# Taking the one-lot delay out of the expert stream: where the scalar engine builds diagonals and the tensor engine sums expert values

A Trainium2 kernel in raw Bass, reviewed for correctness before it was run.

## The reference

~~~python
import jax, jax.numpy as jnp
from jax import lax
import numpy as np
D_MODEL = 1024
BATCH = 1
SEQ = 1024
DEPTH = 1
DEC_BATCH = 1
DEC_SEQ = 32
PAST_LEN = 1024
CHUNK = 64
N_META = 16
HEAD_DIM = 64
FOX_HEADS = 8
SB_HEADS = 8
FOX_WIDTH = FOX_HEADS * HEAD_DIM
SB_WIDTH = SB_HEADS * HEAD_DIM
Q_BLOCK = 128
NORM_EPS = 1e-6
MASK_VALUE = -1e30
PEER_HEADS = 8
PEER_N_KEYS = 128
PEER_N_EXPERTS = PEER_N_KEYS * PEER_N_KEYS
PEER_DK = 256
PEER_HALF = PEER_DK // 2
PEER_TOPK = 16
PEER_BLOCK = 256
IN_SIZES = (FOX_WIDTH, FOX_WIDTH, FOX_WIDTH, FOX_HEADS, SB_WIDTH, SB_WIDTH, SB_WIDTH, D_MODEL, D_MODEL)
IN_WIDTH = sum(IN_SIZES)
SPLIT_POINTS = tuple(int(s) for s in np.cumsum(IN_SIZES)[:-1])
kernel_name = "gated_fox_stickbreak_peer_stream_step"
def rms_norm(x, g):
    xf = x.astype(jnp.float32)
    y = xf * lax.rsqrt(jnp.mean(xf * xf, axis=-1, keepdims=True) + NORM_EPS)
    return (y * g.astype(jnp.float32)).astype(x.dtype)
def sweep_query_blocks(block_fn, q_arrays, q_pos):
    lq = q_pos.shape[0]
    blk = min(Q_BLOCK, lq)
    nb = -(-lq // blk)
    pad = nb * blk - lq
    def to_blocks(a):
        a = jnp.pad(a, [(0, 0), (0, pad)] + [(0, 0)] * (a.ndim - 2))
        a = a.reshape(a.shape[0], nb, blk, *a.shape[2:])
        return jnp.moveaxis(a, 1, 0)
    blocks = tuple(to_blocks(a) for a in q_arrays)
    pos = jnp.pad(q_pos, (0, pad), constant_values=-1).reshape(nb, blk)
    out = lax.map(lambda args: block_fn(args[0], *args[1]), (pos, blocks))
    out = jnp.moveaxis(out, 0, 1)
    return out.reshape(out.shape[0], nb * blk, *out.shape[3:])[:, :lq]
def fox_attention(q, c_q, k, v, c_k, q_pos, k_pos):
    scale = HEAD_DIM ** -0.5
    ck_t = jnp.transpose(c_k, (0, 2, 1))
    def block(qpos, qb, cqb):
        s = jnp.einsum('bqhd,bkhd->bhqk', qb, k).astype(jnp.float32) * scale
        s = s + (jnp.transpose(cqb, (0, 2, 1))[..., None] - ck_t[:, :, None, :])
        valid = k_pos[None, :] <= qpos[:, None]
        p = jax.nn.softmax(jnp.where(valid, s, MASK_VALUE), axis=-1)
        return jnp.einsum('bhqk,bkhd->bqhd', p.astype(v.dtype), v)
    return sweep_query_blocks(block, (q, c_q), q_pos)
def stick_breaking_attention(q, k, v, q_pos, k_pos):
    scale = HEAD_DIM ** -0.5
    def block(qpos, qb):
        z = jnp.einsum('bqhd,bkhd->bhqk', qb, k).astype(jnp.float32) * scale
        valid = k_pos[None, :] < qpos[:, None]
        m = jnp.where(valid, jax.nn.log_sigmoid(-z), 0.0)
        tail = lax.cumsum(m, axis=3, reverse=True) - m
        a = jnp.where(valid, jnp.exp(jax.nn.log_sigmoid(z) + tail), 0.0)
        return jnp.einsum('bhqk,bkhd->bqhd', a.astype(v.dtype), v)
    return sweep_query_blocks(block, (q,), q_pos)
def token_mixers(n, fox_k_past, fox_v_past, fox_logf_past, sb_k_past, sb_v_past,
                 w_in, b_forget, fox_q_norm, fox_k_norm, w_o_fox, w_o_sb, w_out):
    bsz, lq, _ = n.shape
    past = fox_k_past.shape[1]
    proj = n @ w_in
    fq, fk, fv, ff, sq, sk, sv, ga, gb = jnp.split(proj, SPLIT_POINTS, axis=-1)
    heads = lambda t, h: t.reshape(bsz, lq, h, HEAD_DIM)
    fq = rms_norm(heads(fq, FOX_HEADS), fox_q_norm)
    fk = rms_norm(heads(fk, FOX_HEADS), fox_k_norm)
    fv = heads(fv, FOX_HEADS)
    logf = jax.nn.log_sigmoid((ff + b_forget).astype(jnp.float32))
    sq, sk, sv = heads(sq, SB_HEADS), heads(sk, SB_HEADS), heads(sv, SB_HEADS)
    q_pos = past + jnp.arange(lq, dtype=jnp.int32)
    k_pos = jnp.arange(past + lq, dtype=jnp.int32)
    fk_all = jnp.concatenate([fox_k_past.astype(fk.dtype), fk], axis=1)
    fv_all = jnp.concatenate([fox_v_past.astype(fv.dtype), fv], axis=1)
    c = jnp.cumsum(jnp.concatenate([fox_logf_past.astype(jnp.float32), logf], axis=1), axis=1)
    sk_all = jnp.concatenate([sb_k_past.astype(sk.dtype), sk], axis=1)
    sv_all = jnp.concatenate([sb_v_past.astype(sv.dtype), sv], axis=1)
    o_fox = fox_attention(fq, c[:, past:], fk_all, fv_all, c, q_pos, k_pos)
    o_sb = stick_breaking_attention(sq, sk_all, sv_all, q_pos, k_pos)
    y_fox = o_fox.reshape(bsz, lq, FOX_WIDTH) @ w_o_fox
    y_sb = o_sb.reshape(bsz, lq, SB_WIDTH) @ w_o_sb
    merged = jax.nn.sigmoid(ga) * y_fox + jax.nn.sigmoid(gb) * y_sb
    return merged @ w_out, (fk, fv, logf, sk, sv)
def peer_ffn(n, w_peer_q, sub_keys_1, sub_keys_2, expert_u, expert_v):
    shape = n.shape
    x = n.reshape(-1, D_MODEL)
    t = x.shape[0]
    blk = min(PEER_BLOCK, t)
    nb = -(-t // blk)
    xb = jnp.pad(x, ((0, nb * blk - t), (0, 0))).reshape(nb, blk, D_MODEL)
    def block(xt):
        q = (xt @ w_peer_q).reshape(blk, PEER_HEADS, 2, PEER_HALF)
        s1 = jnp.einsum('thc,nc->thn', q[:, :, 0], sub_keys_1).astype(jnp.float32)
        s2 = jnp.einsum('thc,nc->thn', q[:, :, 1], sub_keys_2).astype(jnp.float32)
        v1, i1 = lax.top_k(s1, PEER_TOPK)
        v2, i2 = lax.top_k(s2, PEER_TOPK)
        cand = (v1[..., :, None] + v2[..., None, :]).reshape(blk, PEER_HEADS, PEER_TOPK * PEER_TOPK)
        sc, ci = lax.top_k(cand, PEER_TOPK)
        e1 = jnp.take_along_axis(i1, ci // PEER_TOPK, axis=-1)
        e2 = jnp.take_along_axis(i2, ci % PEER_TOPK, axis=-1)
        eidx = e1 * PEER_N_KEYS + e2
        g = jax.nn.softmax(sc, axis=-1)
        act = jax.nn.gelu(jnp.einsum('thkd,td->thk', expert_u[eidx], xt), approximate=False)
        w = (g * act.astype(jnp.float32)).astype(expert_v.dtype)
        return jnp.einsum('thk,thkd->td', w, expert_v[eidx])
    out = lax.map(block, xb).reshape(nb * blk, D_MODEL)[:t]
    return out.reshape(shape).astype(n.dtype)
def layer_forward(x, fox_k_past, fox_v_past, fox_logf_past, sb_k_past, sb_v_past,
                  norm_mix, w_in, b_forget, fox_q_norm, fox_k_norm, w_o_fox, w_o_sb, w_out,
                  norm_ffn, w_peer_q, sub_keys_1, sub_keys_2, expert_u, expert_v):
    y, rows = token_mixers(rms_norm(x, norm_mix), fox_k_past, fox_v_past, fox_logf_past,
                           sb_k_past, sb_v_past, w_in, b_forget, fox_q_norm, fox_k_norm,
                           w_o_fox, w_o_sb, w_out)
    h = x + y
    out = h + peer_ffn(rms_norm(h, norm_ffn), w_peer_q, sub_keys_1, sub_keys_2, expert_u, expert_v)
    return out, rows
def run_stack(x, past_of_layer, weights):
    rows = []
    for layer in range(DEPTH):
        x, r = layer_forward(x, *past_of_layer(layer), *(p[layer] for p in weights))
        rows.append(r)
    new_rows = tuple(jnp.stack(list(col), axis=0) for col in zip(*rows))
    return x, new_rows
def setup_inputs(seed: int = 0) -> dict:
    key = jax.random.key(seed)
    ks = jax.random.split(key, 24)
    nrm = lambda k, shape, s=1.0: jax.random.normal(k, shape, jnp.float32) * s
    cache_len = N_META + PAST_LEN
    return {
        "x_prompt": nrm(ks[0], (BATCH, SEQ, D_MODEL)),
        "x_sample": nrm(ks[1], (DEC_BATCH, DEC_SEQ, D_MODEL)),
        "cache_fox_k": nrm(ks[2], (DEPTH, DEC_BATCH, cache_len, FOX_HEADS, HEAD_DIM)),
        "cache_fox_v": nrm(ks[3], (DEPTH, DEC_BATCH, cache_len, FOX_HEADS, HEAD_DIM)),
        "cache_fox_logf": jax.nn.log_sigmoid(2.0 + nrm(ks[4], (DEPTH, DEC_BATCH, cache_len, FOX_HEADS), 0.5)),
        "cache_sb_k": nrm(ks[5], (DEPTH, DEC_BATCH, cache_len, SB_HEADS, HEAD_DIM)),
        "cache_sb_v": nrm(ks[6], (DEPTH, DEC_BATCH, cache_len, SB_HEADS, HEAD_DIM)),
        "meta_tokens": nrm(ks[7], (N_META, D_MODEL)),
        "norm_mix": 1.0 + nrm(ks[8], (DEPTH, D_MODEL), 0.02),
        "w_in": nrm(ks[9], (DEPTH, D_MODEL, IN_WIDTH), D_MODEL ** -0.5),
        "b_forget": 2.0 + nrm(ks[10], (DEPTH, FOX_HEADS), 0.1),
        "fox_q_norm": 1.0 + nrm(ks[11], (DEPTH, HEAD_DIM), 0.02),
        "fox_k_norm": 1.0 + nrm(ks[12], (DEPTH, HEAD_DIM), 0.02),
        "w_o_fox": nrm(ks[13], (DEPTH, FOX_WIDTH, D_MODEL), FOX_WIDTH ** -0.5),
        "w_o_sb": nrm(ks[14], (DEPTH, SB_WIDTH, D_MODEL), SB_WIDTH ** -0.5),
        "w_out": nrm(ks[15], (DEPTH, D_MODEL, D_MODEL), D_MODEL ** -0.5),
        "norm_ffn": 1.0 + nrm(ks[16], (DEPTH, D_MODEL), 0.02),
        "w_peer_q": nrm(ks[17], (DEPTH, D_MODEL, PEER_HEADS * PEER_DK), D_MODEL ** -0.5),
        "peer_sub_keys_1": nrm(ks[18], (DEPTH, PEER_N_KEYS, PEER_HALF), PEER_HALF ** -0.5),
        "peer_sub_keys_2": nrm(ks[19], (DEPTH, PEER_N_KEYS, PEER_HALF), PEER_HALF ** -0.5),
        "expert_u": nrm(ks[20], (DEPTH, PEER_N_EXPERTS, D_MODEL), D_MODEL ** -0.5),
        "expert_v": nrm(ks[21], (DEPTH, PEER_N_EXPERTS, D_MODEL), PEER_HEADS ** -0.5),
    }
def reference(x_prompt, x_sample, cache_fox_k, cache_fox_v, cache_fox_logf, cache_sb_k, cache_sb_v,
              meta_tokens, norm_mix, w_in, b_forget, fox_q_norm, fox_k_norm, w_o_fox, w_o_sb, w_out,
              norm_ffn, w_peer_q, peer_sub_keys_1, peer_sub_keys_2, expert_u, expert_v):
    weights = (norm_mix, w_in, b_forget, fox_q_norm, fox_k_norm, w_o_fox, w_o_sb, w_out,
               norm_ffn, w_peer_q, peer_sub_keys_1, peer_sub_keys_2, expert_u, expert_v)
    bsz = x_prompt.shape[0]
    dt = x_prompt.dtype
    meta = jnp.broadcast_to(meta_tokens.astype(dt)[None], (bsz, N_META, D_MODEL))
    x_full = jnp.concatenate([meta, x_prompt], axis=1)
    empty_fox = jnp.zeros((bsz, 0, FOX_HEADS, HEAD_DIM), dt)
    empty_logf = jnp.zeros((bsz, 0, FOX_HEADS), jnp.float32)
    empty_sb = jnp.zeros((bsz, 0, SB_HEADS, HEAD_DIM), dt)
    prompt_past = lambda layer: (empty_fox, empty_fox, empty_logf, empty_sb, empty_sb)
    y_full, (fk_p, fv_p, fl_p, sk_p, sv_p) = run_stack(x_full, prompt_past, weights)
    y_prompt = y_full[:, N_META:]
    sample_past = lambda layer: (cache_fox_k[layer], cache_fox_v[layer], cache_fox_logf[layer],
                                 cache_sb_k[layer], cache_sb_v[layer])
    y_sample, (fk_s, fv_s, fl_s, sk_s, sv_s) = run_stack(x_sample, sample_past, weights)
    return (y_prompt, y_sample, fk_p, fv_p, fl_p, sk_p, sv_p, fk_s, fv_s, fl_s, sk_s, sv_s)
_drawn_inputs = setup_inputs
def setup_inputs(seed=0):
    import zlib
    import numpy as np
    out = dict(_drawn_inputs(seed))
    spreads = {}
    factors = {'cache_fox_logf': 74.27,
     'norm_mix': 2.693,
     'fox_q_norm': 5.33,
     'fox_k_norm': 3.129,
     'norm_ffn': 4.852}
    for name, (base, spread) in spreads.items():
        noise = np.random.default_rng([zlib.crc32(name.encode()), seed]).standard_normal(out[name].shape)
        drawn = base * np.exp(spread * noise) if base else spread * noise
        out[name] = __import__('jax').numpy.asarray(drawn.astype(out[name].dtype))
    for name, factor in factors.items():
        out[name] = (out[name] * factor).astype(out[name].dtype)
    return out
~~~

## The kernel before

This version passed the check below.

Parts that the change does not touch are left out, as marked.

~~~python
from contextlib import ExitStack
import concourse.bass as bass
from concourse import mybir
F32 = mybir.dt.float32
F32R = mybir.dt.float32r
BF16 = mybir.dt.bfloat16
U32 = mybir.dt.uint32
ALU = mybir.AluOpType
ACT = mybir.ActivationFunctionType
AX = mybir.AxisListType
P = 128
D = 1024
KD = D // P
HEADS = 8
DH = 64
WID = HEADS * DH
META = 16
NP = META + 1024
NS = 32
PAST = META + 1024
KS = PAST + NS
T = NP + NS
TILES = -(-T // P)
LAST = T - (TILES - 1) * P
EPS = 1e-6
MASK = -1e30
KINDS = 2
BANK = 512
START = 1
NK = 128
TOPK = 16
PAIRS = HEADS // 2
PW = 2 * DH
LOT = 4
NU = 9
ND = 4
LOTS = NK // LOT
WAVES = (((0,),), ((1, 2),), ((3, 4),), ((5, 6),), ((7,), (8,)))
CHUNKS = 16
NW = 3
CW = 4 * BANK
# ... lines 42 to 65 left out
def project(nc, io, dram, keep, consts):
    cq = keep["cq"]
    ident = consts["ident"]
    CH = 10
    NST, NPS = 4, 4
    with ExitStack() as ctx:
        sb = lambda n, s, d=F32: ctx.enter_context(nc.sbuf_tensor(n, s, d))
        sem = lambda n: ctx.enter_context(nc.semaphore(n))
# ... lines 74 to 94 left out
        ps = [ctx.enter_context(nc.psum_tensor(f"ps{i}", [P, BANK], F32)) for i in range(NPS)]
        pt = [ctx.enter_context(nc.psum_tensor(f"pt{i}", [P, BANK], F32)) for i in range(2)]
        pf = ctx.enter_context(nc.psum_tensor("pf", [P, BANK], F32))
        pc = ctx.enter_context(nc.psum_tensor("pc", [P, BANK], F32))
# ... lines 99 to 130 left out
        QK = (0, 1, 3, 4)
# ... lines 132 to 370 left out
class Plan:
    def __init__(self):
# ... lines 373 to 411 left out
        self.tiles = [sum(subs, ()) for subs in WAVES]
        self.lots = {}
        for g in range(1, len(WAVES)):
            steps = [("attend", g, s) for s in range(self.end[g] - self.first[g])]
            steps += [("merge", g, s) for s in range(len(merge_steps(self.tiles[g])))]
            first, count = self.tiles[g - 1][0] * LOTS, len(self.tiles[g - 1]) * LOTS
            for i, step in enumerate(steps):
                self.lots[step] = range(first + i * count // len(steps), first + (i + 1) * count // len(steps))
        self.rest = range(self.tiles[-1][0] * LOTS, ALL_SLOTS // LOT)
    def on_dve(self, k):
        j = k % NK
# ... lines 423 to 432 left out
EXPERT_PARTS = 5
ALL_SLOTS = (TILES - 1) * NK + NK // 4
# ... lines 435 to 438 left out
def stream(nc, io, dram, keep, consts):
# ... lines 440 to 445 left out
    with ExitStack() as ctx:
        sb = lambda n, s, d=F32: ctx.enter_context(nc.sbuf_tensor(n, s, d))
        sem = lambda n: ctx.enter_context(nc.semaphore(n))
# ... lines 449 to 494 left out
        qh = [carve(2, 2 * P) for _ in range(2)]
        rest = [carve(4, NK) for _ in range(2)]
        top = [carve(2, HEADS, TOPK) for _ in range(2)]
        idx = [carve(2, HEADS, TOPK).bitcast(U32) for _ in range(2)]
# ... lines 499 to 508 left out
        pv = ctx.enter_context(nc.psum_tensor("pv", [P, D], F32))
        pb = ctx.enter_context(nc.psum_tensor("pb", [P, 6, BANK], F32))
# ... lines 511 to 570 left out
        with nc.Block() as block:
# ... lines 572 to 684 left out
            def _(pe):
# ... lines 686 to 688 left out
                    diag_at = w - r
                    half = slice(hh * DH, (hh + 1) * DH)
                    pe.wait_ge(pair_in[pair % 2], plan.pair_loaded[pair])
                    for m, c0, c1 in plan.pieces[n]:
                        if m >= 3:
                            kind, count = plan.taken[m - 3]
                            pe.wait_ge(piece_taken[kind], count)
                        masked = c1 > diag_at
                        mm = nc.tensor.matmul(pb[0:r, m % 3, 0:c1 - c0], qt[k][pair % 2][half, tj * P:tj * P + r],
                                              kt[k][pair % 2][half, c0:c1], start=True, stop=not masked)
                        if masked:
                            m0 = max(diag_at, c0)
                            mm = nc.tensor.matmul(pb[0:r, m % 3, m0 - c0:c1 - c0], ident_b[:, 0:r],
                                                  masks[:, k, m0 - diag_at:c1 - diag_at], start=False, stop=True)
                        mm.then_inc(scored, 1)
                def turn(n, group):
                    g, pair, cki, hp, hh, t, ti, tj, k = plan.units[n]
                    r = query_rows(t)
                    i, blocks = plan.turns[n][group]
                    if group == 0:
                        pe.wait_ge(probs, n + 1)
                    if i >= 2:
                        pe.wait_ge(turned_out, i - 1)
                    for j, (slot, c0, w) in enumerate(blocks):
                        mm = nc.tensor.transpose(pb[0:w, 3 + i % 2, j * P:j * P + r], prob[k][plan.kind_no[n] % 2][0:r, c0:c0 + w],
                                                 ident[0:r, 0:r])
                    mm.then_inc(turned, 1)
                def values(n):
                    g, pair, cki, hp, hh, t, ti, tj, k = plan.units[n]
                    r = query_rows(t)
                    pe.wait_ge(turned_out, plan.turns[n][-1][0] + 1)
                    if n:
                        pe.wait_ge(o_out, n)
                    blocks = key_blocks(t)
                    for j, (slot, c0, w) in enumerate(blocks):
                        mm = nc.tensor.matmul(po[0:r], probt[n % 2][0:w, slot, 0:r],
                                              vt[k][pair % 2][0:w, slot, hh * DH:(hh + 1) * DH],
                                              start=j == 0, stop=j == len(blocks) - 1)
                    mm.then_inc(summed_up, 1)
                def background(b):
                    t = tile_of(b * LOT)
                    for k in range(b * LOT, (b + 1) * LOT):
                        if plan.on_dve(k):
                            continue
                        n = pe_slots[k]
                        first, last = pe_slots[t * NK], pe_slots[slots_to(t)] - 1
                        if n == first and t:
                            pe.wait_ge(ended, t)
                        pe.wait_ge(uv_in[k % NU], 16 * (k // NU + 1))
                        pe.wait_ge(diag_made, n + 1)
                        for c in range(2):
                            mm = nc.tensor.matmul(pv[:, c * BANK:(c + 1) * BANK], diag[n % ND][:],
                                                  uv[k % NU][:, 1, c * BANK:(c + 1) * BANK], start=n == first, stop=n == last)
                        mm.then_inc(valued, 1)
                def fold():
                    pe.wait_ge(sel_made, 1)
                    pe.wait_ge(closed, TILES)
                    for c in range(2):
                        mm = nc.tensor.matmul(pb[0:NS, c, :], sel[:], held[(TILES - 1) % 2][:, c * BANK:(c + 1) * BANK], start=True, stop=True)
                    mm.then_inc(folded, 1)
                def beside(step):
                    for b in plan.lots.get(step, ()):
                        if b:
                            background(b - 1)
                def attend(g):
                    n0, units = plan.first[g], plan.end[g] - plan.first[g]
                    for s in range(-2, units + 2):
                        if 2 <= s:
                            values(n0 + s - 2)
                        turns = len(plan.turns[n0 + s - 1]) if 0 < s <= units else 0
                        for i in range(turns):
                            turn(n0 + s - 1, i)
                        if s + 2 < units:
                            scores(n0 + s + 2)
                        if 0 <= s < units:
                            beside(("attend", g, s))
                def merge(g):
                    tiles = plan.tiles[g]
                    nt = len(tiles)
                    width = sum(query_rows(t) for t in tiles)
                    chunk = lambda c: g * CHUNKS + c
                    def turn_outputs():
                        pe.wait_ge(o_out, plan.end[g])
                        for ti, t in enumerate(tiles):
                            r = query_rows(t)
                            if ti:
                                pe.wait_ge(ot_out, t)
                            for k in range(KINDS):
                                for f in range(4):
                                    mm = nc.tensor.transpose(pturn[:, k * 4 + f, 0:r], o[k][ti][0:r, f * P:(f + 1) * P], ident[0:r, 0:r])
                            mm.then_inc(o_turned, 1)
                    def project_outputs(c):
                        pe.wait_ge(ot_out, tiles[-1] + 1)
                        for k in range(KINDS):
                            n = chunk(c * 2 + k)
                            pe.wait_ge(chunk_in[n % NW], 16 * (n // NW + 1))
                            for ti, t in enumerate(tiles):
                                r = query_rows(t)
                                if c and k == 0:
                                    pe.wait_ge(merged, 2 * tiles[0] + ti + 1)
                                for f in range(4):
                                    mm = nc.tensor.matmul(pb[0:r, ti * 2 + k, :], ot[:, k * 4 + f, ti * P:ti * P + r],
                                                          wring[n % NW][:, f * BANK:(f + 1) * BANK], start=f == 0, stop=f == 3)
                                if k:
                                    mm.then_inc(y_ready, 1)
                            if k == 0:
                                mm.then_inc(chunk_used, 1)
                    def turn_merged():
                        for ti, t in enumerate(tiles):
                            r = query_rows(t)
                            pe.wait_ge(merged, 2 * tiles[0] + nt + ti + 1)
                            if ti:
                                pe.wait_ge(mt_out, t)
                            for f in range(KD):
                                mm = nc.tensor.transpose(pturn[:, f, 0:r], gate[ti][0:r, 0, f * P:(f + 1) * P], ident[0:r, 0:r])
                            mm.then_inc(m_turned, 1)
                    def project_merged(c):
                        pe.wait_ge(mt_out, tiles[-1] + 1)
                        for half in range(2):
                            n = chunk(4 + c * 2 + half)
                            pe.wait_ge(chunk_in[n % NW], 16 * (n // NW + 1))
                            for ti, t in enumerate(tiles):
                                r = query_rows(t)
                                for f in range(4):
                                    mm = nc.tensor.matmul(pb[0:r, ti * 2 + c, :], mt[:, half * 4 + f, ti * P:ti * P + r],
                                                          wring[n % NW][:, f * BANK:(f + 1) * BANK],
# ... lines 815 to 817 left out
                            if half == 0:
                                mm.then_inc(chunk_used, 1)
                    def turn_normed():
                        for ti, t in enumerate(tiles):
                            r = query_rows(t)
                            pe.wait_ge(nr_ready, t + 1)
                            if ti:
                                pe.wait_ge(n2_out, t)
                            for f in range(KD):
                                mm = nc.tensor.transpose(pturn[:, f, 0:r], nr[t % 3][0:r, f * P:(f + 1) * P], ident[0:r, 0:r])
                            mm.then_inc(n_turned, 1)
                    def queries(h):
                        n = chunk(8 + h)
                        if h == 0:
                            pe.wait_ge(n2_out, tiles[-1] + 1)
                        pe.wait_ge(chunk_in[n % NW], 16 * (n // NW + 1))
                        if h >= 2:
                            pe.wait_ge(q_out, wave_heads(g) + h - 1)
                        for half in range(2):
                            for f in range(KD):
                                mm = nc.tensor.matmul(pb[:, 4 + h % 2, half * 2 * P:half * 2 * P + width],
                                                      wring[n % NW][:, (f * 2 + half) * P:(f * 2 + half + 1) * P], n2t[:, f, 0:width],
                                                      start=f == 0, stop=f == KD - 1)
                        mm.then_inc(q_ready, 1)
                    def scores_of(h):
                        pe.wait_ge(q_out, wave_heads(g) + h + 1)
                        for ti, t in enumerate(tiles):
                            r = query_rows(t)
                            i = h // 2 * nt + ti
                            if h % 2 == 0 and i >= 4:
                                pe.wait_ge(s_used, banks_before(g) + i - 3)
                            for half in range(2):
                                mm = nc.tensor.matmul(pb[0:r, i % 4, (h % 2 * 2 + half) * P:(h % 2 * 2 + half + 1) * P],
                                                      qh[h % 2][:, half, ti * P:ti * P + r], skt[:, half, :], start=True, stop=True)
                            if h % 2:
                                mm.then_inc(s_ready, 1)
                        if h % 2 == 0:
                            mm.then_inc(s_made, 1)
                    for s, step in enumerate(merge_steps(tiles)):
                        if step[0] == "outputs":
                            turn_outputs()
                        elif step[0] == "y":
                            project_outputs(step[1])
                        elif step[0] == "merged":
                            turn_merged()
                        elif step[0] == "h":
                            project_merged(step[1])
                        elif step[0] == "turned":
                            turn_normed()
                        elif step[0] == "queries":
                            h = step[1]
                            queries(h)
                            if h:
                                scores_of(h - 1)
                            if h == HEADS - 1:
                                scores_of(h)
                        beside(("merge", g, s))
                pe.wait_ge(sk_in, 32)
                for g in range(len(WAVES)):
                    attend(g)
                    merge(g)
                for b in plan.rest:
                    background(b - 1)
                background(plan.rest[-1])
                fold()
            @block.scalar
            def _(act):
                step = Chain(act, act_step)
                def magnitudes(n):
                    g, pair, cki, hp, hh, t, ti, tj, k = plan.units[n]
                    r, w, i = query_rows(t), keys_of(t), plan.kind_no[n]
                    if k == 0:
                        return
                    if i >= 2:
                        before = plan.unit_of[1, i - 2]
                        act.wait_ge(turned, plan.turns[before][-1][0] + 1)
                        act.wait_ge(exponent, i - 1)
                    z, mag = prob[1][i % 2], low[i % 2]
                    for m, c0, c1 in plan.pieces[n]:
                        act.wait_ge(scored, m + 1)
                        nc.scalar.activation(z[0:r, c0:c1], pb[0:r, m % 3, 0:c1 - c0], ACT.Copy)
                        nc.scalar.activation(mag[0:r, c0:c1], pb[0:r, m % 3, 0:c1 - c0], ACT.Abs).then_inc(piece_taken[1], 1)
                    act.wait_ge(piece_taken[1], plan.taken[plan.pieces[n][-1][0]][1])
                    step(nc.scalar.activation(mag[0:r, 0:w], mag[0:r, 0:w], ACT.Exp, scale=-1.0))
                    nc.scalar.activation(mag[0:r, 0:w], mag[0:r, 0:w], ACT.Ln, bias=1.0).then_inc(magnitude, 1)
                def probabilities(n):
                    g, pair, cki, hp, hh, t, ti, tj, k = plan.units[n]
                    r, w, i = query_rows(t), keys_of(t), plan.kind_no[n]
                    p = prob[k][i % 2][0:r, 0:w]
                    if k == 0:
                        act.wait_ge(minimum, i + 1)
                        nc.scalar.activation(p, p, ACT.Exp, scale=-1.0, bias=stat[0:r, i % 2, 0:1],
                                             accum_out=stat[0:r, i % 2, 1:2]).then_inc(probs, 1)
                    else:
                        act.wait_ge(exponent, i + 1)
                        nc.scalar.activation(p, p, ACT.Exp).then_inc(probs, 1)
                def turn_out(n):
                    r = query_rows(plan.units[n][5])
                    if n >= 2:
                        act.wait_ge(summed_up, n - 1)
                    for i, blocks in plan.turns[n]:
                        act.wait_ge(turned, i + 1)
                        whole = [slot for slot, c0, w in blocks if w == P]
                        copies = [(j, slot, w) for j, (slot, c0, w) in enumerate(blocks) if w < P]
                        src = pb[:, 3 + i % 2, :].rearrange("p (j q) -> p j q", q=P)
                        if whole:
                            ins = nc.scalar.activation(probt[n % 2][:, whole[0]:whole[-1] + 1, 0:r], src[:, 0:len(whole), 0:r], ACT.Copy)
                        for j, slot, w in copies:
                            ins = nc.scalar.activation(probt[n % 2][0:w, slot, 0:r], src[0:w, j, 0:r], ACT.Copy)
                        ins.then_inc(turned_out, 1)
                def take_output(n):
                    g, pair, cki, hp, hh, t, ti, tj, k = plan.units[n]
                    r, i, h = query_rows(t), plan.kind_no[n], hp * 2 + hh
                    if k == 0:
                        act.wait_ge(inverted, i + 1)
                    act.wait_ge(summed_up, n + 1)
                    nc.scalar.activation(o[k][ti][0:r, h * DH:(h + 1) * DH], po[0:r], ACT.Copy,
                                         scale=1.0 if k else stat[0:r, i % 2, 2:3]).then_inc(o_out, 1)
                def diagonals(b):
                    act.wait_ge(weighted, b + 1)
                    for k in range(b * LOT, (b + 1) * LOT):
                        if plan.on_dve(k):
                            continue
                        n = pe_slots[k]
                        if n >= ND:
                            act.wait_ge(valued, n - ND + 1)
                        nc.scalar.activation(diag[n % ND][:], ident[:], ACT.Copy,
                                             scale=wgt[b % 2][:, k % LOT:k % LOT + 1]).then_inc(diag_made, 1)
                def gelus(b):
                    act.wait_ge(dotted, (b + 1) * LOT)
                    if b >= 2:
                        act.wait_ge(weighted, b - 1)
                    nc.scalar.activation(gel[b % 2][:], dots[b % 2][:], ACT.Gelu).then_inc(gelu, 1)
                def ahead(step):
                    for b in list(plan.lots.get(step, ()))[:1]:
                        if b:
                            diagonals(b - 1)
                def behind(step):
                    for i, b in enumerate(plan.lots.get(step, ())):
                        if i:
                            diagonals(b - 1)
                        gelus(b)
                def attend(g):
                    n0, units = plan.first[g], plan.end[g] - plan.first[g]
                    nc.scalar.preload_act_table_set("natural_log_exp_and_others")
                    for s in range(-2, units + 2):
                        inside = 0 <= s < units
                        if 0 <= s + 1 < units:
                            magnitudes(n0 + s + 1)
                        if 0 < s <= units:
                            turn_out(n0 + s - 1)
                        if inside:
                            probabilities(n0 + s)
                            ahead(("attend", g, s))
                        if s >= 2:
                            take_output(n0 + s - 2)
                        if inside:
                            behind(("attend", g, s))
                            if plan.lots.get(("attend", g, s), ()):
                                nc.scalar.preload_act_table_set("natural_log_exp_and_others")
                def merge(g):
                    tiles = plan.tiles[g]
                    width = sum(query_rows(t) for t in tiles)
                    def take_outputs():
                        for ti, t in enumerate(tiles):
                            r = query_rows(t)
                            act.wait_ge(o_turned, t + 1)
                            nc.scalar.activation(ot[:, :, ti * P:ti * P + r], pturn[:, :, 0:r], ACT.Copy).then_inc(ot_out, 1)
                    def take_merged():
                        for ti, t in enumerate(tiles):
                            r = query_rows(t)
                            act.wait_ge(m_turned, t + 1)
                            nc.scalar.activation(mt[:, :, ti * P:ti * P + r], pturn[:, :, 0:r], ACT.Copy).then_inc(mt_out, 1)
                    def norm():
                        for ti, t in enumerate(tiles):
                            r = query_rows(t)
                            act.wait_ge(h_added, 2 * tiles[0] + len(tiles) + ti + 1)
                            if t >= 3:
                                act.wait_ge(dotted, slots_to(t - 3))
                            row = nr[t % 3][0:r]
                            nc.scalar.activation(row, xh[ti][0:r], ACT.Square, accum_out=st[0:r, 0:1]).then_inc(h_sq, 1)
                            act.wait_ge(h_ms, t + 1)
                            nc.scalar.activation(st[0:r, 2:3], st[0:r, 1:2], ACT.Sqrt).then_inc(h_rt, 1)
                            act.wait_ge(h_rs, t + 1)
                            nc.scalar.activation(row, xh[ti][0:r], ACT.Copy, scale=st[0:r, 3:4]).then_inc(h_normed, 1)
                    def take_normed():
                        for ti, t in enumerate(tiles):
                            r = query_rows(t)
                            act.wait_ge(n_turned, t + 1)
                            nc.scalar.activation(n2t[:, :, ti * P:ti * P + r], pturn[:, :, 0:r], ACT.Copy).then_inc(n2_out, 1)
                    def take_queries(h):
                        act.wait_ge(q_ready, wave_heads(g) + h + 1)
                        if h >= 2 and h % 2 == 0:
                            act.wait_ge(s_made, g * PAIRS + h // 2)
                        if h >= 2 and h % 2:
                            act.wait_ge(s_ready, banks_before(g) + h // 2 * len(tiles))
                        nc.scalar.activation(qh[h % 2][:, :, 0:width], pb[:, 4 + h % 2, :].rearrange("p (a q) -> p a q", a=2)[:, :, 0:width],
                                             ACT.Copy).then_inc(q_out, 1)
                    for s, step in enumerate(merge_steps(tiles)):
                        ahead(("merge", g, s))
                        if step[0] == "outputs":
                            take_outputs()
                        elif step[0] == "merged":
                            take_merged()
                        elif step[0] == "norm":
                            norm()
                        elif step[0] == "turned":
                            take_normed()
                        elif step[0] == "queries":
                            take_queries(step[1])
                        elif step[0] == "experts" and step[2] == EXPERT_PARTS - 2:
                            t = tiles[step[1]]
                            r = query_rows(t)
                            act.wait_ge(shifted, t + 1)
                            nc.scalar.activation(ex[0:r], ex[0:r], ACT.Exp).then_inc(expd, 1)
                        behind(("merge", g, s))
                for g in range(len(WAVES)):
                    attend(g)
                    merge(g)
                for b in plan.rest:
                    diagonals(b - 1)
                    gelus(b)
                diagonals(plan.rest[-1])
            @block.vector
            def _(dve):
                step = Chain(dve, dve_step)
                count = [0]
                def mark(ins):
                    ins.then_inc(picked, 1)
                    count[0] += 1
                    return count[0]
                def invert(n):
                    g, pair, cki, hp, hh, t, ti, tj, k = plan.units[n]
                    if k:
                        return
                    r, i = query_rows(t), plan.kind_no[n]
                    dve.wait_ge(probs, n + 1)
                    nc.vector.reciprocal(stat[0:r, i % 2, 2:3], stat[0:r, i % 2, 1:2]).then_inc(inverted, 1)
                def exponents(n):
                    g, pair, cki, hp, hh, t, ti, tj, k = plan.units[n]
                    r, w, i, h = query_rows(t), keys_of(t), plan.kind_no[n], hp * 2 + hh
                    p = prob[k][i % 2]
                    if k == 0:
                        dve.wait_ge(ck_in[cki % 3], 16 * (cki // 3 + 1))
                        if i >= 2:
                            dve.wait_ge(turned, plan.turns[plan.unit_of[0, i - 2]][-1][0] + 1)
                        for m, c0, c1 in plan.pieces[n]:
                            dve.wait_ge(scored, m + 1)
                            nc.vector.scalar_tensor_tensor(out=p[0:r, c0:c1], in0=ck[cki % 3][0:r, c0:c1], scalar=cq[0:r, t, h:h + 1],
                                                           in1=pb[0:r, m % 3, 0:c1 - c0], op0=ALU.subtract,
                                                           op1=ALU.subtract).then_inc(piece_taken[0], 1)
                        dve.wait_ge(piece_taken[0], plan.taken[plan.pieces[n][-1][0]][1])
                        nc.vector.tensor_reduce(stat[0:r, i % 2, 0:1], p[0:r, 0:w], AX.X, ALU.min).then_inc(minimum, 1)
                    else:
                        dve.wait_ge(magnitude, i + 1)
                        z, mag = p[0:r, 0:w], low[i % 2][0:r, 0:w]
                        step(nc.vector.scalar_tensor_tensor(out=mag, in0=z, scalar=0.0, in1=mag, op0=ALU.max, op1=ALU.add))
                        step(nc.vector.tensor_tensor_scan(soft[0:r, 0:w][:, ::-1], ones[0:r, 0:1].to_broadcast([r, w]), mag[:, ::-1], 0.0,
                                                          ALU.mult, ALU.add))
                        nc.vector.tensor_tensor(z, z, soft[0:r, 0:w], ALU.subtract).then_inc(exponent, 1)
                def dot(b):
                    row = normed_row(tile_of(b * LOT))
                    for k in range(b * LOT, (b + 1) * LOT):
                        dve.wait_ge(uv_in[k % NU], 16 * (k // NU + 1))
                        u = uv[k % NU][:, 0, :]
                        nc.vector.tensor_tensor_reduce(out=u, in0=u, in1=row[:], scale=1.0, scalar=0.0, op0=ALU.mult, op1=ALU.add,
                                                       accum_out=dots[b % 2][:, k % LOT:k % LOT + 1]).then_inc(dotted, 1)
                def weigh(b):
                    t = tile_of(b * LOT)
                    w = wgt[b % 2]
                    dve.wait_ge(gelu, b + 1)
                    if b >= 2:
                        dve.wait_ge(diag_made, pe_slots[(b - 1) * LOT])
                        dve.wait_ge(summed, dve_slots[(b - 1) * LOT])
                    nc.vector.tensor_tensor(w[:], gel[b % 2][:], lot_gates(b), ALU.mult).then_inc(weighted, 1)
                    dve.wait_ge(weighted, b + 1)
                    if b * LOT - t * NK == LOT and t:
                        close(t - 1)
                    for k in range(b * LOT, (b + 1) * LOT):
                        if not plan.on_dve(k):
                            continue
                        n, v = dve_slots[k], uv[k % NU][:, 1, :]
                        if n:
                            dve.wait_ge(summed, n)
                        if k % NK == 0:
# ... lines 1103 to 1113 left out
                def close_samples():
# ... lines 1115 to 1121 left out
                    nc.vector.tensor_tensor(hb[0:NS].rearrange("p (c n) -> p c n", c=2), hb[0:NS].rearrange("p (c n) -> p c n", c=2),
                                            pb[0:NS, 0:2, :], ALU.add).then_inc(ended, 1)
                def lots(step):
                    for b in plan.lots.get(step, ()):
                        dot(b)
                        weigh(b)
                def attend(g):
                    n0, units = plan.first[g], plan.end[g] - plan.first[g]
                    for s in range(-2, units + 2):
# ... lines 1131 to 1135 left out
                        if inside:
                            lots(("attend", g, s))
                def top16(values, scores, left, index):
                    rows = range(len(values))
# ... lines 1140 to 1153 left out
                def pick_halves(g, hp, ti):
# ... lines 1155 to 1160 left out
                    top16([top[ti][0:r, half, h] for half, h in part], [pb[0:r, i % 4, j * P:(j + 1) * P] for j in range(4)],
                          [rest[i % 2][0:r, j] for j in range(4)], [idx[ti][0:r, half, h] for half, h in part])
                    dve.wait_ge(picked, count[0])
                    dve.sem_inc(s_used, 1)
# ... lines 1165 to 1203 left out
                def numbers(r, i):
# ... lines 1205 to 1211 left out
                    dve.wait_ge(picked, last)
                def merge(g):
                    tiles = plan.tiles[g]
                    def merge_rows(c):
# ... lines 1216 to 1245 left out
                    for s, name in enumerate(merge_steps(tiles)):
# ... lines 1247 to 1256 left out
                        elif name[0] == "experts":
                            pick_experts(tiles[name[1]], name[1], name[2])
                        lots(("merge", g, s))
                step(nc.vector.memset(ones[:], 1.0))
                nc.vector.tensor_reduce(sel[:], ident[:].rearrange("p (s t) -> p t s", s=4), AX.X, ALU.add).then_inc(sel_made, 1)
                for g in range(len(WAVES)):
                    attend(g)
                    merge(g)
                for b in plan.rest:
                    dot(b)
                    weigh(b)
                close_samples()
def constants(nc, consts):
    with ExitStack() as ctx:
        made = ctx.enter_context(nc.semaphore("made"))
# ... lines 1272 to 1286 left out
def build(nc, io):
# ... lines 1288 to 1291 left out
    dram = {n: nc.dram_tensor(f"scratch_{n}", list(s), F32, kind="Internal").ap() for n, s in dram.items()}
    consts, keep = {}, {}
    with ExitStack() as ctx:
        def sb(group, n, s, d=F32):
            group[n] = ctx.enter_context(nc.sbuf_tensor(n, s, d))
# ... lines 1297 to 1304 left out
OUTPUTS = [
# ... lines 1306 to 1313 left out
def kernel(**inputs):
# ... lines 1315 to 1340 left out
    io = {n: nc.dram_tensor(n, list(v.shape), mybir.dt.from_np(v.dtype), kind="ExternalInput").ap() for n, v in arrays.items()}
    for n, shape, _ in OUTPUTS:
        io[n] = nc.dram_tensor(f"out_{n}", list(shape), F32, kind="ExternalOutput").ap()
# ... lines 1344 to 1347 left out
~~~

## The change

The expert lots of earlier tiles are streamed beside the attention and merge steps of later waves. The tensor engine's weighted sum and the scalar engine's diagonals used to handle lot `b - 1` while the vector engine dotted lot `b`. The change puts diagonals and weighted sum of a lot into that lot's own step. On the scalar engine one `beside(step)` then replaces `ahead` and `behind`, and on both engines the trailing calls after the last lot are gone.

~~~diff
--- before.py
+++ after.py
@@ -747,10 +747,9 @@
                         mm = nc.tensor.matmul(pb[0:NS, c, :], sel[:], held[(TILES - 1) % 2][:, c * BANK:(c + 1) * BANK], start=True, stop=True)
                     mm.then_inc(folded, 1)
                 def beside(step):
                     for b in plan.lots.get(step, ()):
-                        if b:
-                            background(b - 1)
+                        background(b)
                 def attend(g):
                     n0, units = plan.first[g], plan.end[g] - plan.first[g]
                     for s in range(-2, units + 2):
                         if 2 <= s:
@@ -876,10 +875,9 @@
                 for g in range(len(WAVES)):
                     attend(g)
                     merge(g)
                 for b in plan.rest:
-                    background(b - 1)
-                background(plan.rest[-1])
+                    background(b)
                 fold()
             @block.scalar
             def _(act):
                 step = Chain(act, act_step)
@@ -947,17 +945,12 @@
                     act.wait_ge(dotted, (b + 1) * LOT)
                     if b >= 2:
                         act.wait_ge(weighted, b - 1)
                     nc.scalar.activation(gel[b % 2][:], dots[b % 2][:], ACT.Gelu).then_inc(gelu, 1)
-                def ahead(step):
-                    for b in list(plan.lots.get(step, ()))[:1]:
-                        if b:
-                            diagonals(b - 1)
-                def behind(step):
-                    for i, b in enumerate(plan.lots.get(step, ())):
-                        if i:
-                            diagonals(b - 1)
+                def beside(step):
+                    for b in plan.lots.get(step, ()):
                         gelus(b)
+                        diagonals(b)
                 def attend(g):
                     n0, units = plan.first[g], plan.end[g] - plan.first[g]
                     nc.scalar.preload_act_table_set("natural_log_exp_and_others")
                     for s in range(-2, units + 2):
@@ -967,13 +960,12 @@
                         if 0 < s <= units:
                             turn_out(n0 + s - 1)
                         if inside:
                             probabilities(n0 + s)
-                            ahead(("attend", g, s))
                         if s >= 2:
                             take_output(n0 + s - 2)
                         if inside:
-                            behind(("attend", g, s))
+                            beside(("attend", g, s))
                             if plan.lots.get(("attend", g, s), ()):
                                 nc.scalar.preload_act_table_set("natural_log_exp_and_others")
                 def merge(g):
                     tiles = plan.tiles[g]
@@ -1013,9 +1005,8 @@
                             act.wait_ge(s_ready, banks_before(g) + h // 2 * len(tiles))
                         nc.scalar.activation(qh[h % 2][:, :, 0:width], pb[:, 4 + h % 2, :].rearrange("p (a q) -> p a q", a=2)[:, :, 0:width],
                                              ACT.Copy).then_inc(q_out, 1)
                     for s, step in enumerate(merge_steps(tiles)):
-                        ahead(("merge", g, s))
                         if step[0] == "outputs":
                             take_outputs()
                         elif step[0] == "merged":
                             take_merged()
@@ -1029,16 +1020,15 @@
                             t = tiles[step[1]]
                             r = query_rows(t)
                             act.wait_ge(shifted, t + 1)
                             nc.scalar.activation(ex[0:r], ex[0:r], ACT.Exp).then_inc(expd, 1)
-                        behind(("merge", g, s))
+                        beside(("merge", g, s))
                 for g in range(len(WAVES)):
                     attend(g)
                     merge(g)
                 for b in plan.rest:
-                    diagonals(b - 1)
                     gelus(b)
-                diagonals(plan.rest[-1])
+                    diagonals(b)
             @block.vector
             def _(dve):
                 step = Chain(dve, dve_step)
                 count = [0]
~~~

## The check

The check is the build for the chip, then a run in the instruction-level simulator with its race detector on. The run must end, and the outputs must be finite and agree with the reference within bounds. The ways it can end:

A. it passes
B. a data race: two accesses to the same memory (SBUF, PSUM or DRAM) that nothing orders, a PSUM bank conflict among them
C. a semaphore race: a wait that different increments can meet, or an increment or clear that is not ordered with a wait and can change what the wait sees
D. deadlock or hang: instructions wait on each other for ever, whether the build finds the cycle, the simulator stops, or the run times out
E. NaN or inf turns up in an output or on the way
F. wrong values: finite, but they differ from the reference by more than the check allows
G. a read of memory that was never written or still holds another tile's data, or an access out of bounds
H. the build refuses the kernel: no space, an operand or instruction that the hardware rules do not allow, or a check of the builder such as low-precision accumulation
I. the chip stops the program with an error

## The review, before the run

**Counts.** Every lot still gets one `gelus`, one `diagonals` and one `background`. The old forms skipped `b == 0` and finished with `plan.rest[-1]`; the new forms run each `b` directly. Totals of `gelu`, `diag_made` and `valued` are unchanged.

**Buffers, safe.**
- `diag[n % ND]`: ACT waits `valued, n - ND + 1`. A lot has at most 4 PE slots and ND is 4, so `diagonals(b)` needs only lots up to `b - 1` from PE.
- `wgt[b % 2]`: `weigh(b)` waits `diag_made` and `summed` through lot `b - 2`.
- `gel[b % 2]`: `gelus(b)` waits `weighted, b - 1`.
- `dots[b % 2]`: `weigh(b - 1)` has already waited for gelu `b - 1`, and so for `b - 2`.
- `uv`, NU = 9: the last slot of lot `b` reuses slot `4b - 6`, in lot `b - 2`. Earlier consumption only adds slack.
- `pv`: `background` waits `ended, t` before a tile's first matmul, so no overwrite can precede the close.
- Shapes, dtypes, PSUM banks and arithmetic are untouched. The Gelu and exp/ln table sets are still switched around the lots.

**Order across engines inside a step.** PE at attend step s runs `values(s-2)`, `turn(s-1)`, `scores(s+2)`, then `background`. ACT runs `magnitudes(s+1)`, `turn_out(s-1)`, `probabilities(s)`, `take_output(s-2)`, then `beside`. DVE runs its lots at the end of the step. For an ordinary lot, PE waits for ACT and DVE to finish the same step, and both need only PE work already issued. That holds in the visible attend code.

**Tile boundary: least trust.** The first PE slot of tile t has `if n == first and t: pe.wait_ge(ended, t)`. `close(t - 1)` must supply that increment, and it runs in `weigh` under `if b * LOT - t * NK == LOT and t`. That is the second lot of tile t, lot `32t + 1`. The old delay made this fit, because `background(32t)` ran beside lot `32t + 1`. Now it runs beside lot `32t`, and the close has not moved.

Wave 1 streams tile 0, where `t` is 0 and there is no wait. Wave 2 streams tiles 1 and 2: `first` = 32, `count` = 64. Its steps are 32 attend units (8 heads, 2 kinds, 2 tiles) plus the merge steps, so N > 32 and `64 // N` is at most 1. Lots 32 and 33 therefore fall in different steps. For N up to 64, lot 32 is in `("attend", 2, 0)` and lot 33 in step 1.

1. PE, step 0: `background(32)` reaches tile 1's first PE slot and waits `ended >= 1`.
2. `ended` rises in `close(0)`, inside DVE's `weigh(33)`, behind `dve.wait_ge(gelu, b + 1)`, which is gelu >= 34.
3. ACT must issue `gelus(33)` in step 1, but `turn_out(n0)` comes first there and waits `act.wait_ge(turned, i + 1)`.
4. That `turned` comes from PE's `turn(n0, 0)` in PE step 1, behind the `background(32)` that is waiting.

PE waits for DVE, DVE for ACT, ACT for PE. Each engine runs its own stream in order and meets the others only at semaphores (the Trainium skill, "Trainium Architecture — The Big Picture"), so nothing breaks the ring. If N exceeds 64 the two lots are still a step apart and the same ring forms one step later.

In `plan.rest` this cannot happen: ACT goes straight from `diagonals(b)` to `gelus(b + 1)`. The run stops long before that.

The one escape is `on_dve`, whose body is not shown. If it gave all four slots of a tile's first lot to DVE, the wait would move to lot `32t + 1` and be met in the same step. Nothing shown suggests such a split.

Before wave 2 no race or bad value appears: all the buffer waits above still hold.

Chances: A 6%, B 2%, C 1%, D 88%, E 0.5%, F 1%, G 0.5%, H 0.5%, I 0.5%.

Forecast: D

## The result

The version deadlocked.

~~~text
DeadlockException: Deadlock detected!
simulate(): machine quiescent with 8 timeline(s) still parked — deadlock:
  core 0 I-15606: parked on SemWait { wait: SyncWait { sync_type: semaphore, id: 153, ant_name: Some("turned_b"), wait_mode: sem_ge_imm, wait_value: Some(49), wait_reg: None }, receive_overhead_ns: 8 }
  core 0 I-15608: parked on DeviceAcquire { device: Engine { engine: Activation, component: WAIT_STAGE }, role: OTHER, parts: DeviceParts { mask: 65535, mode: 0 } }
  core 0 I-15610: parked on DeviceAcquire { device: Engine { engine: Activation, component: WAIT_STAGE }, role: OTHER, parts: DeviceParts { mask: 65535, mode: 0 } }
  core 0 I-15612: parked on DeviceAcquire { device: Engine { engine: Activation, component: WAIT_STAGE }, role: OTHER, parts: DeviceParts { mask: 65535, mode: 0 } }
  core 0 I-21288: parked on SemWait { wait: SyncWait { sync_type: semaphore, id: 202, ant_name: Some("gelu"), wait_mode: sem_ge_imm, wait_value: Some(34), wait_reg: None }, receive_overhead_ns: 11 }
  core 0 I-2490: parked on SemWait { wait: SyncWait { sync_type: semaphore, id: 155, ant_name: Some("summed_up"), wait_mode: sem_ge_imm, wait_value: Some(56), wait_reg: None }, receive_overhead_ns: 0 }
  core 0 I-3383: parked on SemWait { wait: SyncWait { sync_type: semaphore, id: 206, ant_name: Some("valued"), wait_mode: sem_ge_imm, wait_value: Some(81), wait_reg: None }, receive_overhead_ns: 8 }
  core 0 I-8674: parked on SemWait { wait: SyncWait { sync_type: semaphore, id: 212, ant_name: Some("ended"), wait_mode: sem_ge_imm, wait_value: Some(1), wait_reg: None }, receive_overhead_ns: 12 }
  Core 0: ACT waits for PE, PE waits for DVE, DVE waits for ACT.
  Core 0: ACT is stuck at I-15606 (Activation, kernel.py:922): turned_b (Sem153) is 48 and must be >= 49. PE I-8690 (Matmult, kernel.py:713) would add 1, but comes 13 instructions after I-8674, where PE is stuck; 223 more instructions would add to it.
  Core 0: PE is stuck at I-8674 (EventSemaphore, just before kernel.py:740): ended (Sem212) is 0 and must be >= 1. DVE I-21296 (TensorTensor, kernel.py:1103) would add 1, but comes 5 instructions after I-21288, where DVE is stuck; 8 more instructions would add to it.
  Core 0: DVE is stuck at I-21288 (EventSemaphore, just before kernel.py:1082): gelu (Sem202) is 33 and must be >= 34. ACT I-15613 (Activation, kernel.py:948) would add 1, but comes 5 instructions after I-15606, where ACT is stuck; 230 more instructions would add to it.
[cut]
~~~

## The repair

A later version passed the same check. Against the failing version:

~~~diff
--- before.py
+++ after.py
@@ -1075,19 +1075,19 @@
                 def weigh(b):
                     t = tile_of(b * LOT)
                     w = wgt[b % 2]
                     dve.wait_ge(gelu, b + 1)
                     if b >= 2:
                         dve.wait_ge(diag_made, pe_slots[(b - 1) * LOT])
                         dve.wait_ge(summed, dve_slots[(b - 1) * LOT])
                     nc.vector.tensor_tensor(w[:], gel[b % 2][:], lot_gates(b), ALU.mult).then_inc(weighted, 1)
                     dve.wait_ge(weighted, b + 1)
-                    if b * LOT - t * NK == LOT and t:
+                    if b * LOT == t * NK and t:
                         close(t - 1)
                     for k in range(b * LOT, (b + 1) * LOT):
                         if not plan.on_dve(k):
                             continue
                         n, v = dve_slots[k], uv[k % NU][:, 1, :]
                         if n:
                             dve.wait_ge(summed, n)
                         if k % NK == 0:
                             nc.vector.tensor_scalar(held[t % 2][:], v, w[:, k % LOT:k % LOT + 1], None, ALU.mult).then_inc(summed, 1)
~~~

## Why

The change moved `background(b)` and `diagonals(b)` one lot earlier but left DVE's close of a finished tile where it was. PE's first matmul of tile t is guarded by `if n == first and t: pe.wait_ge(ended, t)`. DVE raises `ended` through `close(t - 1)`, under `if b * LOT - t * NK == LOT and t`. That condition holds for lot 32t + 1, the second lot of the tile. Before the change, `background(b - 1)` ran tile t's first lot beside lot 32t + 1, so wait and close fell in one step. Afterwards the wait falls in the step of lot 32t.

The stop is at t = 1. The tool's numbers fix the lots: `ended` must reach 1, and `gelu` is 33 and must reach 34, which is the wait of `weigh(33)`. Here 33 * 4 - 128 = 4 = LOT, so `close(0)` lies in that call.

Wave 2 streams tiles 1 and 2 from lot 32. PE is stuck ahead of the transpose that would make `turned` 49. Waves 0 and 1 have 16 + 32 = 48 units. With one turn each (the left-out plan decides this, and the count fits), turn 48 is the first of wave 2.

In code order:
- PE, wave 2 step 0: `background(32)` waits for `ended`. Step 1 comes later, with `turn(n0, 0)`, which raises `turned` to 49.
- ACT, step 0: gelu and diagonals of lot 32 are issued. Step 1: `turn_out(n0)` waits `act.wait_ge(turned, i + 1)`. `gelus(33)` follows it in the stream.
- DVE: `dot(33)`, then `weigh(33)` waits `dve.wait_ge(gelu, b + 1)`. `close(0)` follows it.

So PE waits for DVE, DVE for ACT and ACT for PE. The tool prints these three edges, with each supplier some instructions behind the point where its engine is stuck.

The repair is the single line `if b * LOT == t * NK and t:`. It moves `close(t - 1)` into `weigh(32t)`. For t = 1 that call waits for gelu 33, which ACT issues in step 0, before the step-1 `turn_out` that needs PE. `weighted` is raised before the close, so `diagonals(32)` is not held up by it either. DVE can then raise `ended` while PE waits at `background(32)`, and PE goes on to `turn(n0, 0)`.

The close also has its data in time: PE has already issued `background(31)`, the last lot of tile 0, before it reaches the wait. This cures the ring and does not merely silence the check; the later version passed, and the printed repair has no other changed line.

Not settled: the body of `close` is left out, so its own waits cannot be read here; the passing run shows only that they were met. Two further parked waits, on `summed_up` for 56 and `valued` for 81, are outside the printed ring, and their engines are not named. Whether later tile boundaries would have stopped the failing version too was not run.

## On a chip

The chip would hang as well: the ring is made of semaphore waits in three in-order instruction streams, and no timing can satisfy it. This rests on the order of the code, and on the Trainium skill, "Debugging Trainium Hangs", which gives dependencies or semaphore waits that cannot be met as a cause of kernel hangs. It was not run on a chip.

## The review in hindsight

The review was right in letter and place. The deciding step was to set the lot where PE waits against the lot where DVE closes: "Now it runs beside lot `32t`, and the close has not moved." It then checked that lots 32 and 33 fall in different steps and followed ACT to `turn_out(n0)`. The tool printed the same three edges, down to gelu 34.

It left one escape open, that `on_dve` might give all four slots of a tile's first lot to DVE. The run closes it: PE is stuck on `ended` ahead of the transpose that brings `turned` to 49, so a PE slot of tile 1 lies in lot 32. The remark on N above 64 was not tested, since the stop came in the first case. No real flaw shows.

## What to carry to other kernels

When work is moved one trip earlier on some engines, list every event that was placed to suit the old delay and check that it moved too. The rare trips deserve the first look: here ordinary lots were fine, and only the tile boundary carried the extra `ended` wait. For each such wait, find the trip in which the supplier issues its increment, then read what every engine on that path must pass first; if one of them needs something the waiter issues later, the engines form a ring.
